# A change to a kernel

A Trainium2 kernel in raw Bass. Each change is traced through the code before it is run; then its result is given, and at the end why.

## The inputs

From the reference program:

~~~python
D_MODEL = 1024
BATCH = 1
SEQ = 256
DEPTH = 2
GROUP_WIDTH = D_MODEL // 4
N_GROUPS = 5
MIX_WIDTH = N_GROUPS * GROUP_WIDTH
POOL_WINDOWS = (2, 4, 8, 16)
POOL_CH = GROUP_WIDTH // len(POOL_WINDOWS)
CONV_WIDTH = 31
SHORT_CONV_WIDTH = 3
DIFF_HEADS = 4
DIFF_HEAD_DIM = GROUP_WIDTH // (2 * DIFF_HEADS)
MEM_HEADS = 4
MEM_HEAD_DIM = GROUP_WIDTH // MEM_HEADS
N_MEM = 256
Q_BLOCK = 128
PEER_HEADS = 8
PEER_N_KEYS = 128
PEER_N_EXPERTS = PEER_N_KEYS * PEER_N_KEYS
PEER_TOPK = 16
PEER_QUERY_DIM = 256
PEER_HALF = PEER_QUERY_DIM // 2
PEER_CHUNK = 128
EPS = 1e-6
IN_COLS = 10 * GROUP_WIDTH
IN_SPLITS = (GROUP_WIDTH, 3 * GROUP_WIDTH, 6 * GROUP_WIDTH, 9 * GROUP_WIDTH)
CHUNK = 64
N_MIXERS = 2
CONV_WIDTH_2 = 4
D_RNN = D_MODEL
LRU_BLOCKS = 8
LRU_BLOCK_W = D_RNN // LRU_BLOCKS
RG_C = 8.0
GDN_HEAD_DIM = 128
GDN_HEADS = max(4, D_MODEL // GDN_HEAD_DIM)
GDN_DK = GDN_HEAD_DIM
GDN_DV = GDN_HEAD_DIM
GDN_HK = GDN_HEADS * GDN_DK
GDN_HV = GDN_HEADS * GDN_DV
def setup_inputs(seed=0):
    out = dict(first_inputs(seed))
    for name, value in second_inputs(seed + 1).items():
        if name != "x":
            out[name + "_2"] = value
    return out
def setup_inputs(seed=0):
    import zlib
    import numpy as np
    out = dict(_drawn_inputs(seed))
    spreads = {}
    factors = {'conv_ln_g': 4.605,
     'conv_ln_b': 5.542,
     'diff_qk_norm': 3.674,
     'diff_subln': 5.76,
     'mem_norm': 3.932,
     'mem_qk_norm': 4.085,
     'norm_ffn': 7.346,
     'ada_b_2': 2.859,
     'norm_g_2': 7.913,
     'final_g_2': 8.646,
     'lru_conv_b_2': 8.0,
     'lru_gate_b_2': 24.492,
     'gdn_onorm_g_2': 32.459}
    for name, (base, spread) in spreads.items():
        noise = np.random.default_rng([zlib.crc32(name.encode()), seed]).standard_normal(out[name].shape)
        drawn = base * np.exp(spread * noise) if base else spread * noise
        out[name] = jnp.asarray(drawn.astype(out[name].dtype))
    for name, factor in factors.items():
        out[name] = (out[name] * factor).astype(out[name].dtype)
    return out
~~~

## The kernel

This version passes the check below. Parts that the changes do not touch are left out, as marked.

~~~python
import numpy as np
import concourse.bass as bass
from concourse import mybir
from contextlib import ExitStack
F32 = mybir.dt.float32
U32 = mybir.dt.uint32
F32R = mybir.dt.float32r
BF16 = mybir.dt.bfloat16
ALU = mybir.AluOpType
ACT = mybir.ActivationFunctionType
AX_X = mybir.AxisListType.X
P = 128
D = 1024
KD = D // P
T = 256
# ... lines 16 to 20 left out
NIN = 20
NPROJ = 24
KMIX = NGROUPS * GT
TAPS = 31
SHORT = 3
DH = 32
MH = 64
# ... lines 28 to 36 left out
WSIZE = KMIX * P
# ... lines 38 to 50 left out
C_PSCALE = C_QG + 4
# ... lines 52 to 54 left out
C_POOLW = C_LAM + 4 * DH
# ... lines 56 to 63 left out
NXC = X_DIST + NT * T
ORDER = [2, 3, 4, 5, 0, 1, 12, 13, 14, 15, 16, 17, 6, 7, 8, 9, 10, 11, 18, 19]
N_A, N_GATE, N_POOL, N_SH, N_SB, N_SC, N_Q, N_K, N_V, N_MQ, N_MK, N_MV = 0, 2, 4, 6, 8, 10, 12, 14, 16, 18, 20, 22
# ... lines 67 to 70 left out
N_OUT = NPROJ
N_WQ = N_OUT + KD
# ... lines 73 to 90 left out
DECODE_AT = {at + 4: h for at, h in CHOICE_AT.items()}
EXP_AT = {at + 2: h for at, h in DECODE_AT.items()}
GATES_AT = {at + 8: h for at, h in DECODE_AT.items()}
# ... lines 94 to 112 left out
    def range(self):
        low, high = min(self.nums), max(self.nums)
        assert high - low + 1 == len(self.nums)
        return range(low, high + 1)
class Region:
    def __init__(self, tensor, size):
        self.tensor, self.size, self.at = tensor, size, 0
    def __call__(self, *shape):
        n = int(np.prod(shape))
        view = self.tensor[:, self.at:self.at + n]
        self.at += n
        assert self.at <= self.size, (self.at, self.size)
# ... lines 125 to 131 left out
def first_block(nc, ctx, mem_, ins):
    nc_ps = mem_["ps"]
    xT, xr, big, wring, split, const, work = (mem_[k] for k in ("xT", "xr", "big", "wring", "split", "const", "work"))
# ... lines 135 to 149 left out
    xc = b(NXC)
# ... lines 151 to 167 left out
    inv = xc[:, X_INV:X_INV + GT * T].rearrange("p (a t) -> p a t", a=GT)
    dist = xc[:, X_DIST:X_DIST + NT * T].rearrange("p (a t) -> p a t", a=NT)
    small = b(256)
# ... lines 171 to 177 left out
    r.at = C_GROUP
# ... lines 179 to 200 left out
    r.at = KD * KD * P
# ... lines 202 to 205 left out
    rows_e = [r(ROW) for _ in range((XN_AT - r.at) // ROW)] + mem_["rows"]
# ... lines 207 to 211 left out
    sums_e = [ps_all[:, at:at + D] for at in (6 * 512, 4 * 512)]
    turns_e = [ps_all[:, at:at + D] for at in (0, 2 * 512)]
# ... lines 214 to 253 left out
        nc.vector.scalar_tensor_tensor(w_, w_, 1.0, cact, ALU.mult, ALU.mult, accum_out=cond[:, l, n:n + 1]).then_inc(s("ada_used"), 1)
    def transposes(pe, u):
# ... lines 256 to 260 left out
        for j in range(2 if u < 8 else 4):
            src = mix[:, u % 2, j * P:(j + 1) * P] if u < 8 else probs[:, u % 4, j // 2, (j % 2) * P:(j % 2 + 1) * P]
            last = nc.tensor.transpose(nc_ps[u % 2][:, j * P:(j + 1) * P], src, ident)
# ... lines 264 to 274 left out
    for l in range(LAYERS):
        with nc.Block() as block:
            @block.sync
            def _(sp):
                def load_ada(n):
                    if n >= ADA_SLOTS:
                        sp.wait_ge(s("ada_used"), n - ADA_SLOTS + 1)
                    sp.dma_start(ada[n % ADA_SLOTS], d_ada[l, n]).then_inc(s(f"ada_loaded{n % ADA_SLOTS}"), 16)
                sp.dma_start(par, d_par[l]).then_inc(s("par_loaded"), 16)
                for n in range(N_RING):
                    if n - WSLOTS in PARTED:
                        part_low_wait(sp, PARTED.index(n - WSLOTS))
                    elif n >= WSLOTS:
                        sp.wait_ge(s("w_used"), n - WSLOTS + 1)
                    src = w_source(l, n)
                    sp.dma_start(wring[:, n % WSLOTS, 0:src.shape[1]], src).then_inc(s(f"w_loaded{n % WSLOTS}"), 16)
                    if n == WSLOTS:
                        for m in WQ_AHEAD:
                            sp.dma_start(query_weights(m), d_wq[l, m]).then_inc(s("ahead_loaded"), 16)
                    if n == 0:
                        sp.dma_start(memT, d_mem).then_inc(s("mem_loaded"), 16)
                        sp.dma_start(xc, d_xc).then_inc(s("par_loaded"), 16)
                    if n == 8:
                        sp.wait_ge(s("memn_ready"), KD)
                        sp.dma_start(cact, d_c).then_inc(s("c_loaded"), 16)
# ... lines 300 to 302 left out
                    if n == N_OUT + WSLOTS - 1:
                        for j in range(ADA_SLOTS):
                            if j == 3:
                                sp.wait_ge(s("scores_ready"), 12)
                            if j == 5:
                                sp.wait_ge(s("turned"), 12)
                            load_ada(j)
                        sp.wait_ge(s("sum_diff"), 1)
                        sp.dma_start(sub[:, 0:PH], d_sub[l, 0].rearrange("p (m c) -> p m c", m=PH)).then_inc(s("sub_loaded"), 16)
                        sp.dma_start(sub[:, PH:], d_sub[l, 1].rearrange("p (m c) -> p m c", m=PH)).then_inc(s("sub_loaded"), 16)
            @block.tensor
            def _(pe):
# ... lines 315 to 317 left out
                def sums(out, src, tiles, columns=ones[:, 0:1]):
                    for tt in range(NT):
                        for i in range(tiles):
                            last = nc.tensor.matmul(out[:, tt], src[:, i, tt * P:(tt + 1) * P], columns,
# ... lines 322 to 327 left out
                def total(out, src, ready, first=0, tiles=KD, opened=True, closed=True):
                    for i in range(first, first + tiles):
                        if ready is not None:
                            pe.wait_ge(s(ready), i + 1)
                        last = nc.tensor.matmul(out, ones, src[:, i], start=(opened and i == first), stop=(closed and i == first + tiles - 1))
# ... lines 333 to 335 left out
                for n in range(NPROJ):
                    if n == NIN:
                        pe.wait_ge(s("memn_ready"), KD)
                    if n == N_CONV_MEAN:
# ... lines 340 to 342 left out
                        spread(nc_ps[6][:, T:2 * T], small[:, 4:6].rearrange("p (t c) -> p t c", t=NT)).then_inc(s("spread_mean"), 1)
# ... lines 344 to 349 left out
                    if n == N_CONV_VAR:
# ... lines 351 to 360 left out
                        spread(nc_ps[7][:, T:2 * T], small[:, 6:8].rearrange("p (t c) -> p t c", t=NT)).then_inc(s("spread_var"), 1)
                    src = xn if n < NIN else memn
                    if n not in PARTED:
                        wt = w_tile(n)[:, 0:D].rearrange("p (k c) -> p k c", k=KD)
# ... lines 365 to 375 left out
                    elif n in POSITION_MAJOR:
                        for tt in range(NT):
                            for k in range(KD):
                                last = nc.tensor.matmul(out[:, tt * P:(tt + 1) * P], src[:, k, tt * P:(tt + 1) * P], wt[:, k],
                                                        start=(k == 0), stop=(k == KD - 1))
                    else:
                        for k in range(KD):
                            if n == 0:
                                pe.wait_ge(s("xn_ready"), k + 1)
                            last = nc.tensor.matmul(out[:, 0:T], wt[:, k], src[:, k], start=(k == 0), stop=(k == KD - 1))
# ... lines 386 to 398 left out
                for u in range(12):
# ... lines 400 to 407 left out
                    for j in range(2):
                        if u < 8:
                            h, qt = u // 2, u % 2
                            rows = slice(DH * h, DH * (h + 1))
                            last = nc.tensor.matmul(out[:, j * T:(j + 1) * T], qk[rows, j, qt * P:(qt + 1) * P], qk[rows, 2 + j],
                                                    start=False, stop=True, skip_group_check=True)
                        else:
                            h = u - 8
                            rows = slice(MH * (h % 2), MH * (h % 2 + 1))
                            last = nc.tensor.matmul(out[:, j * T:(j + 1) * T], qk[rows, 4 + h // 2, j * P:(j + 1) * P],
                                                    qk[rows, 6 + h // 2], start=True, stop=True)
# ... lines 419 to 430 left out
                for a in range(2):
                    for h in range(HEADS):
                        rows = slice(MH * (h % 2), MH * (h % 2 + 1))
                        vt = proj[:, (N_V if a == 0 else N_MV) + h // 2]
                        for kt in range(NT):
                            last = nc.tensor.matmul(nc_ps[2 + a][rows, (h // 2) * T:(h // 2 + 1) * T],
# ... lines 437 to 463 left out
                for m in range(KD):
                    wt = w_tile(N_OUT + m)[:, 0:WSIZE].rearrange("p (k c) -> p k c", k=KMIX)
                    if m >= 4:
                        pe.wait_ge(s("out_added"), m - 3)
                    for i, k in enumerate(order):
                        if m == 0 and i % GT == 0:
                            pe.wait_ge(s("cat_ready"), i // (2 * GT) + 1)
                        last = nc.tensor.matmul(nc_ps[4 + m % 4][:, 0:T], wt[:, k], cat[:, k], start=(i == 0), stop=(i == KMIX - 1))
# ... lines 472 to 483 left out
                def query_tile(m):
# ... lines 485 to 488 left out
                    wt = query_weights(m).rearrange("p (k c) -> p k c", k=KD)
                    if m >= 4:
                        pe.wait_ge(s("query_kept"), m - 3)
                    for k in range(KD):
                        last = nc.tensor.matmul(query_bank(m), wt[:, k], xn[:, k], start=(k == 0), stop=(k == KD - 1))
# ... lines 494 to 497 left out
                def first_query(m, tt):
                    wt = w_tile(N_WQ + m)[:, 0:D].rearrange("p (k c) -> p k c", k=KD)
                    for k in range(KD):
                        if m == 0 and tt == 0:
                            pe.wait_ge(s("ffn_ready"), k + 1)
                        last = nc.tensor.matmul(first_query_bank(m, tt), wt[:, k], xn[:, k, tt * P:(tt + 1) * P],
# ... lines 504 to 559 left out
            def _(act):
                def root(src, dst, n, width, ready, done):
                    act.wait_ge(s(ready), 1)
                    nc.scalar.activation(dst, src, ACT.Sqrt, scale=1.0 / width, bias=eps).then_inc(s(done), 1)
                def squares(src, done, ready=None):
                    for k in range(KD):
                        if ready is not None:
                            act.wait_ge(s(ready), k + 1)
                        nc.scalar.activation(sq[:, k], src[:, k], ACT.Square).then_inc(s(done), 1)
# ... lines 569 to 581 left out
                for n in range(NPROJ):
                    if n == N_CONV_MEAN:
                        act.wait_ge(s("sum_conv"), 1)
                        nc.scalar.mul(small[:, 4:6], nc_ps[6][:, 0:2], 1.0 / GW).then_inc(s("mean_conv"), 1)
                    if n == N_CONV_VAR:
                        act.wait_ge(s("pool_out"), 1)
                        for i in range(GT):
                            last = nc.scalar.activation(cat[:, i], nc_ps[5][:, i * T:(i + 1) * T], ACT.Copy,
                                                        scale=par[:, C_PSCALE + i:C_PSCALE + i + 1])
                        last.then_inc(s("pool_kept"), 1)
                        root(nc_ps[7][:, 0:2], small[:, 6:8], 2, GW, "sum_var", "root_conv")
                        act.wait_ge(s("sum_qk"), 1)
                        qs = nc_ps[4][:, 0:NT * 24].rearrange("p (t c) -> p t c", t=NT)
                        rq = small[:, 16:16 + NT * 24].rearrange("p (t c) -> p t c", t=NT)
                        nc.scalar.activation(rq[:, :, 0:8], qs[:, :, 0:8], ACT.Sqrt, scale=1.0, bias=eps_dh)
                        nc.scalar.activation(rq[:, :, 8:16], qs[:, :, 8:16], ACT.Sqrt, scale=1.0 / DH, bias=eps)
                        nc.scalar.activation(rq[:, :, 16:20], qs[:, :, 16:20], ACT.Sqrt, scale=1.0, bias=eps_mh)
                        nc.scalar.activation(rq[:, :, 20:24], qs[:, :, 20:24], ACT.Sqrt, scale=1.0 / MH, bias=eps).then_inc(s("root_qk"), 1)
# ... lines 600 to 618 left out
                for i, g in enumerate((0, 3)):
                    last = nc.scalar.activation(rms_g[g], nc_ps[1][:, i * T:(i + 1) * T], ACT.Sqrt, scale=1.0 / GW, bias=eps)
                last.then_inc(s("root_early"), 1)
                act.wait_ge(s("conv_normed"), 1)
                for i in range(GT):
                    last = nc.scalar.activation(conv[:, 1, i], conv[:, 0, i], ACT.Silu, scale=par[:, C_LNG + i:C_LNG + i + 1],
# ... lines 625 to 627 left out
                nc.scalar.activation(small[:, 100:102], small[:, 102:104], ACT.Exp).then_inc(s("lam_exp"), 1)
                for u in range(12):
# ... lines 630 to 632 left out
                    for j in range(2):
                        c = 112 + 2 * (u % 4) + j
                        last = nc.scalar.activation(probs[:, u % 4, j], nc_ps[4 + u % 4][:, j * T:(j + 1) * T], ACT.Exp, bias=small[:, c:c + 1],
                                                    accum_out=small[:, 128 + 2 * u + j:129 + 2 * u + j])
# ... lines 637 to 653 left out
                nc.scalar.activation(small[:, 8:16], nc_ps[6][:, 0:8], ACT.Sqrt, scale=1.0 / MH, bias=eps).then_inc(s("root_sub"), 1)
                act.wait_ge(s("sum_late"), 1)
                for i, g in enumerate((1, 4)):
                    last = nc.scalar.activation(rms_g[g], nc_ps[1][:, i * T:(i + 1) * T], ACT.Sqrt, scale=1.0 / GW, bias=eps)
# ... lines 658 to 663 left out
                for tt in range(NT):
                    last = nc.scalar.activation(rstd_e[:, tt:tt + 1], nc_ps[2 + tt][:, 511:512], ACT.Sqrt, scale=1.0 / D, bias=eps)
# ... lines 666 to 678 left out
                def score_part(h, tt):
                    return nc.scalar.activation(score[:, h % 4, 2 * tt:2 * tt + 2],
                                                score_bank(h, tt).rearrange("p (a c) -> p a c", a=2),
                                                ACT.Copy, scale=rstd_e[:, tt:tt + 1])
# ... lines 683 to 689 left out
                def best_exp(h):
                    act.wait_ge(s("best_shifted"), h + 1)
                    nc.scalar.activation(ex[:, h], ex[:, h], ACT.Exp).then_inc(s("best_exp"), 1)
                def x_keep(tt):
                    act.wait_ge(s("x_turned"), tt + 1)
                    for c in range(2):
                        last = nc.scalar.activation(x_rows[:, tt, c * 512:(c + 1) * 512], sums_e[tt][:, c * 512:(c + 1) * 512],
                                                    ACT.Copy, scale=rstd_e[:, tt:tt + 1])
                    last.then_inc(s("x_kept"), 1)
                def weight(v):
# ... lines 700 to 706 left out
                    nc.scalar.activation(w, w, ACT.Copy, scale=gate[:, h, tt, a:a + 1]).then_inc(s("gated"), 1)
# ... lines 708 to 710 left out
                    nc.scalar.activation(diag[:, v % NDIAG], ident, ACT.Copy, scale=w).then_inc(s("diag_ready"), 1)
# ... lines 712 to 780 left out
            def _(dve):
# ... lines 782 to 785 left out
                def normed(dst, src, gain, rms_, ready, done):
                    dve.wait_ge(s(ready), 1)
                    for k in range(KD):
                        nc.vector.scalar_tensor_tensor(dst[:, k], src[:, k], gain[:, k:k + 1], rms_, ALU.mult, ALU.mult).then_inc(s(done), 1)
# ... lines 790 to 807 left out
                for j in range(2):
                    a = C_LAM + 2 * DH * j
                    link(nc.vector.tensor_tensor(small[:, 192:192 + DH], par[:, a:a + DH], par[:, a + DH:a + 2 * DH], ALU.mult))
                    link(nc.vector.reduce_sum(small[:, 102 + j:103 + j], small[:, 192:192 + DH], AX_X))
                dve.sem_inc(s("lam_sums"), 1)
# ... lines 813 to 815 left out
                for k in range(TAPS):
                    for i in range(GT):
# ... lines 818 to 823 left out
                        src = hpad[:, i, k:k + T]
                        if k == 0:
                            nc.vector.tensor_scalar(conv[:, 0, i], src, tap, None, ALU.mult).then_inc(s("conv_tap"), 1)
                        else:
                            dve.wait_ge(s("conv_tap"), GT * (k - 1) + i + 1)
                            nc.vector.scalar_tensor_tensor(conv[:, 0, i], src, tap, conv[:, 0, i], ALU.mult, ALU.add).then_inc(s("conv_tap"), 1)
                dve.wait_ge(s("conv_tap"), GT * TAPS)
                dve.sem_inc(s("conv_done"), 1)
                dve.wait_ge(s("short_in"), 1)
                for k in range(SHORT):
                    for i in range(GT):
                        tap = par[:, C_SCONV + i * SHORT + k:C_SCONV + i * SHORT + k + 1]
                        src = spad[:, i, k:k + T]
                        if k == 0:
                            last = nc.vector.tensor_scalar(cat[:, 3 * GT + i], src, tap, None, ALU.mult)
                        else:
                            last = nc.vector.scalar_tensor_tensor(cat[:, 3 * GT + i], src, tap, cat[:, 3 * GT + i], ALU.mult, ALU.add)
# ... lines 841 to 847 left out
                recip(small[:, 6:8], "root_conv", "rstd_conv")
# ... lines 849 to 853 left out
                link(nc.vector.reciprocal(small[:, 16:16 + NT * 24], small[:, 16:16 + NT * 24]))
                rq = small[:, 16:16 + NT * 24].rearrange("p (t c) -> p t c", t=NT)
# ... lines 856 to 862 left out
                for i in range(KD):
                    src = proj[:, N_Q + i] if i < 4 else proj[:, N_MQ + i - 4]
                    gain = par[:, C_QG + i // 2:C_QG + i // 2 + 1]
                    last = nc.vector.scalar_tensor_tensor(qk[:, i], src, gain, nc_ps[4 + i // 2][:, (i % 2) * T:(i % 2 + 1) * T],
# ... lines 867 to 869 left out
                link(nc.vector.tensor_tensor(small[:, 104:105], small[:, 101:102], small[:, 100:101], ALU.subtract))
                link(nc.vector.tensor_tensor(small[:, 104:105], small[:, 104:105], par[:, C_LINIT:C_LINIT + 1], ALU.subtract))
                def maxima(u):
# ... lines 873 to 875 left out
                    nc.vector.tensor_reduce(small[:, 112 + 2 * (u % 4):114 + 2 * (u % 4)], nc_ps[4 + u % 4][:, :].rearrange("p (j k) -> p j k", j=2),
                                            AX_X, ALU.max, negate=True).then_inc(s("max_ready"), 1)
                def combine(u):
                    dve.wait_ge(s("exp_ready"), u + 1)
                    z = small[:, 128 + 2 * u:130 + 2 * u]
                    link(nc.vector.reciprocal(z, z))
                    if u < 8:
                        if u >= 2:
                            dve.wait_ge(s("turned"), u - 1)
                        link(nc.vector.tensor_tensor(z[:, 1:2], z[:, 1:2], small[:, 104:105], ALU.mult))
# ... lines 886 to 903 left out
                link(nc.vector.reciprocal(small[:, 8:16], small[:, 8:16]))
                for tt in range(NT):
                    last = nc.vector.tensor_copy(rexp[:, tt, 0:2].rearrange("p k (h c) -> p (k h) c", h=2),
                                                 small[:, 8 + 4 * tt:12 + 4 * tt].unsqueeze(2).broadcast_to([P, 4, MH]))
                last.then_inc(s("rstd_sub"), 1)
                link(nc.vector.tensor_tensor(small[:, 105:106], par[:, C_SUBLN:C_SUBLN + 1], par[:, C_LINIT + 1:C_LINIT + 2], ALU.mult))
                dve.wait_ge(s("spread_sub"), 1)
                for i in range(GT):
                    last = nc.vector.scalar_tensor_tensor(cat[:, 2 * GT + i], cat[:, 2 * GT + i], small[:, 105:106],
# ... lines 913 to 932 left out
                def choose(a, b):
# ... lines 934 to 955 left out
                    if a is not None and at_a[-1] == NT - 1:
                        dve.sem_inc(s("score_used"), 1)
# ... lines 958 to 990 left out
                def gates(h):
                    dve.wait_ge(s("best_exp"), h + 1)
                    link(nc.vector.reduce_sum(gsum[:, h], ex[:, h], AX_X))
                    link(nc.vector.reciprocal(gsum[:, h], gsum[:, h]))
                    nc.vector.tensor_tensor(gate[:, h], ex[:, h], gsum[:, h].unsqueeze(2).broadcast_to([P, NT, TOPK]), ALU.mult).then_inc(s("gates_ready"), 1)
# ... lines 996 to 1004 left out
                def out_add(tt):
                    dve.wait_ge(s("peer_turned"), tt + 1)
                    at = xT[:, :, tt * P:(tt + 1) * P]
                    link(nc.vector.tensor_tensor(at, at, turns_e[tt].rearrange("p (a t) -> p a t", a=KD), ALU.add))
                choose((0, (0,)), None)
                choose(None, (0, (0,)))
                decode(0, (0,))
                choose((0, (1,)), None)
                choose((1, (0, 1)), (0, (1,)))
                decode(0, (1,))
                gates(0)
                for v in range(UNITS):
                    dot(v)
                    if v in CHOICE_AT:
                        h = CHOICE_AT[v]
                        choose((h + 1, (0, 1)) if h + 1 < PH else None, (h, (0, 1)))
                    if v in DECODE_AT:
                        decode(DECODE_AT[v], (0, 1))
                    if v in GATES_AT:
                        gates(GATES_AT[v])
                    if v == ADD_FIRST_AT:
                        out_add(0)
                out_add(1)
        nc.all_engine_barrier(sems_to_clear=s.range())
LH = 8
CTAPS = 4
RG_C = 8.0
R2 = 5
NPAIR = LH * NT
GRP = 4
LEVELS = (1, 2, 4, 8, 16, 32, 64)
KBANKS = ((4, 5, 6), (7, 0, 1))
Q_NORM = 0
Q_FINAL = Q_NORM + 2 * KD
Q_ADAB = Q_FINAL + KD
Q_LCW = Q_ADAB + 2 * 3 * KD
Q_LCB = Q_LCW + LH * CTAPS
Q_LGB = Q_LCB + LH
Q_LAM = Q_LGB + 2 * LH
Q_GCW = Q_LAM + LH
Q_ONORM = Q_GCW + 3 * LH * CTAPS
Q_ALOG = Q_ONORM + 1
Q_DT = Q_ALOG + LH
NPAR2 = Q_DT + LH
M_TRI, M_LEVEL = 0, P
NMASK = P + len(LEVELS) * P
def softplus_in(nc, dve, link, s, z, w):
    link(nc.vector.tensor_scalar(w[0], z, -1.0, None, ALU.mult))
    link(nc.vector.tensor_tensor(w[0], w[0], z, ALU.min))
    dve.sem_inc(s("sp_in"), 1)
def softplus_out(nc, dve, link, s, out, z, w):
    dve.wait_ge(s("sp_exp"), 1)
    link(nc.vector.tensor_scalar(w[1], w[0], 2.0, None, ALU.add))
    link(nc.vector.reciprocal(w[1], w[1]))
    link(nc.vector.tensor_tensor(w[1], w[1], w[0], ALU.mult))
    link(nc.vector.tensor_tensor(w[2], w[1], w[1], ALU.mult))
    link(nc.vector.tensor_scalar(w[3], w[2], 1.0 / 19, 1.0 / 17, ALU.mult, ALU.add))
    for n in (15, 13, 11, 9, 7, 5, 3, 1):
        link(nc.vector.tensor_tensor(w[3], w[3], w[2], ALU.mult))
        link(nc.vector.tensor_scalar(w[3], w[3], 1.0 / n, None, ALU.add))
    link(nc.vector.tensor_tensor(w[3], w[3], w[1], ALU.mult))
    link(nc.vector.tensor_scalar(w[1], z, 0.0, None, ALU.max))
    link(nc.vector.scalar_tensor_tensor(out, w[3], 2.0, w[1], ALU.mult, ALU.add))
def lru_layer(nc, ctx, m, d_in, d_gate, d_out, d_par):
    ps, xT, big, const, par, cond, ring, split, xr = (m[k] for k in ("ps", "xT", "big", "const", "par2", "cond", "ring2", "split", "xr"))
    s = Sems(nc, ctx, "r_")
    ones, ident, eps = const[:, K_ONES:K_ONES + P], const[:, K_IDENT:K_IDENT + P], const[:, K_EPS:K_EPS + 1]
    b = Region(big, NK * T)
    sq = b(KD, T)
    xn = b(KD, T)
    xpad = b(LH, T + CTAPS - 1)
    xc = b(LH, T)
    zs = b(LH, T)
    rt = b(LH, T)
    it = b(LH, T)
    at = b(LH, T)
    th = b(LH, T)
    hs = b(LH, T)
    rms = b(T)
    small = b(128)
    sp = small[:, 8:16]
# ... lines 1086 to 1093 stand in the diff
        @block.sync
# ... lines 1095 to 1105 stand in the diff
            def tile_of(n):
                pe.wait_ge(s(f"loaded{n % R2}"), 16 * (n // R2 + 1))
                return ring[n % R2].rearrange("p (k c) -> p k c", k=KD)
            def gates(n):
# ... lines 1110 to 1119 stand in the diff
                    pe.wait_ge(s("kept"), n - 3)
                if n < FIRST:
                    wt = tile_of(n)
                    for k in range(KD):
                        pe.wait_ge(s("xn_ready"), k + 1)
                        last = nc.tensor.matmul(ps[n % 4][:, 0:T], wt[:, k], xn[:, k], start=(k == 0), stop=(k == KD - 1))
# ... lines 1126 to 1137 stand in the diff
                    pe.wait_ge(s("x_added"), mm - 3)
                for k in range(KD):
                    if mm == 0 and k % (LH // 2) == 0:
                        pe.wait_ge(s("y_ready"), k // (LH // 2) + 1)
                    last = nc.tensor.matmul(ps[mm % 4][:, 0:T], wt[:, k], hs[:, k], start=(k == 0), stop=(k == KD - 1))
                last.then_inc(s("used"), 1)
        @block.scalar
        def _(act):
            norm_act(nc, act, s, ps[4][:, 0:T], sq, xT, rms, eps)
            modulate_act(nc, act, s, xn, cd)
            for n in range(FIRST, FIRST + SPLITS):
                chunk_high(nc, act, s, split, ring, n, FIRST)
            act.wait_ge(s("sp_in"), 1)
            nc.scalar.activation(w4[0], w4[0], ACT.Exp).then_inc(s("sp_exp"), 1)
            act.wait_ge(s("pads"), 1)
            def gates_keep(n):
                for g in range(2):
                    i = 2 * n + g
                    act.wait_ge(s("gates"), i + 1)
# ... lines 1157 to 1162 stand in the diff
                    tap = Q_LCW + n * CTAPS + CTAPS - 1
                    nc.scalar.activation(xc[:, n], ps[n % 4][:, 0:T], ACT.Identity, scale=par[:, tap:tap + 1],
                                         bias=par[:, Q_LCB + n:Q_LCB + n + 1]).then_inc(s("kept"), 1)
                else:
# ... lines 1167 to 1180 stand in the diff
                nc.scalar.activation(th[:, v], th[:, v], ACT.Sqrt).then_inc(s("mult_ready"), 1)
            for i in range(2):
                v = slice(i * (LH // 2), (i + 1) * (LH // 2))
                nc.scalar.activation(zs[:, v], zs[:, v], ACT.Silu).then_inc(s("z_ready"), 1)
        @block.gpsimd
        def _(pool):
            nc.gpsimd.memset(xpad[:, :, 0:CTAPS - 1], 0.0).then_inc(s("pads"), 1)
            for i in range(2):
                v = slice(i * (LH // 2), (i + 1) * (LH // 2))
                pool.wait_ge(s("gates_kept"), (i + 1) * LH)
                nc.gpsimd.tensor_tensor(it[:, v], it[:, v], xc[:, v], ALU.mult).then_inc(s("ix_ready"), 1)
        @block.vector
        def _(dve):
            link = Link(dve, s("dve_link"))
            dve.wait_ge(s("par_loaded"), 16)
            link(nc.vector.tensor_tensor(cond[:, :, :], cond[:, :, :], par[:, Q_ADAB:Q_ADAB + 6 * KD].rearrange("p (l c) -> p l c", l=2), ALU.add))
            dve.sem_inc(s("cond_ready"), 1)
            norm_dve(nc, dve, link, s, rms, xT, xn, gain, par[:, Q_NORM:Q_NORM + KD], cd)
            x_parts(nc, dve, s, xr, xn)
            link(nc.vector.tensor_scalar(small[:, 24:32], par[:, Q_LAM:Q_LAM + LH], -1.0, None, ALU.mult))
            softplus_in(nc, dve, link, s, small[:, 24:32], w4)
            for n in range(FIRST, NIN2):
# ... lines 1203 to 1212 stand in the diff
                dve.wait_ge(s("a_ready"), n + 2)
                v = slice(n, n + 2)
                link(nc.vector.tensor_tensor(hs[:, v], at[:, v], at[:, v], ALU.mult))
                nc.vector.scalar_tensor_tensor(flat(th[:, v]), flat(hs[:, v]), 1.0, flat(th[:, v]), ALU.add, ALU.mult).then_inc(s("m2_ready"), 1)
            for i, v in enumerate(halves):
                dve.wait_ge(s("mult_ready"), i + 1)
                dve.wait_ge(s("ix_ready"), i + 1)
                link(nc.vector.tensor_tensor(th[:, v], th[:, v], it[:, v], ALU.mult))
                for n in range(i * HL, (i + 1) * HL):
                    last = nc.vector.tensor_tensor_scan(hs[:, n], at[:, n], th[:, n], 0.0, ALU.mult, ALU.add)
                link(last)
                dve.wait_ge(s("z_ready"), i + 1)
                nc.vector.tensor_tensor(hs[:, v], hs[:, v], zs[:, v], ALU.mult).then_inc(s("y_ready"), 1)
            for mm in range(KD):
                dve.wait_ge(s("used"), N_O + mm + 1)
                nc.vector.scalar_tensor_tensor(xT[:, mm], ps[mm % 4][:, 0:T], cd[:, 2 * KD + mm:2 * KD + mm + 1], xT[:, mm],
                                               ALU.mult, ALU.add).then_inc(s("x_added"), 1)
    nc.all_engine_barrier(sems_to_clear=s.range())
def flat(v):
    return v.rearrange("p a b -> p (a b)")
def causal_conv(nc, dve, s, n0, src, dst, par, at):
    dve.wait_ge(s("kept"), n0 + 2)
    taps = CTAPS - 1
    for j in range(taps):
        for n in (n0, n0 + 1):
            tap = par[:, at + n * CTAPS + j:at + n * CTAPS + j + 1]
            if j > 0:
                dve.wait_ge(s("convolved_tap"), n0 * taps + 2 * j + (n - n0) - 1)
            nc.vector.scalar_tensor_tensor(dst[:, n], src[:, n, j:j + T], tap, dst[:, n], ALU.mult, ALU.add).then_inc(s("convolved_tap"), 1)
    for i in range(2):
        dve.wait_ge(s("convolved_tap"), (n0 + 2) * taps - 1 + i)
        dve.sem_inc(s("convolved"), 1)
def chunk_high(nc, act, s, split, ring, n, first=0):
    act.wait_ge(s(f"loaded{n % R2}"), 16 * (n // R2 + 1))
    if n - first >= SPLITS:
        act.wait_ge(s("used"), n - SPLITS + 1)
    nc.scalar.copy(split[:, n % SPLITS, 0], ring[n % R2]).then_inc(s("hi_done"), 1)
def chunk_low(nc, dve, s, split, ring, n, first=0):
    dve.wait_ge(s("hi_done"), n - first + 1)
    nc.vector.tensor_tensor(split[:, n % SPLITS, 1], ring[n % R2], split[:, n % SPLITS, 0].bitcast(F32), ALU.subtract).then_inc(s("lo_done"), 1)
def chunk_product(nc, pe, s, out, split, xr, n, first=0):
    pe.wait_ge(s("lo_done"), n - first + 1)
    for k in range(KD):
        if n == first:
            pe.wait_ge(s("x_parts"), k + 1)
        for a, x in ((0, 0), (0, 1), (1, 0)):
            last = nc.tensor.matmul(out, split[:, n % SPLITS, a, k * P:(k + 1) * P], xr[:, x, k],
                                    start=(k == 0 and a == 0 and x == 0), stop=(k == KD - 1 and a == 1))
    return last
def x_parts(nc, dve, s, xr, xn):
    for k in range(KD):
        dve.wait_ge(s("xn_ready"), k + 1)
        nc.vector.tensor_copy(xr[:, 0, k], xn[:, k]).then_inc(s("x_high"), 1)
    for k in range(KD):
        dve.wait_ge(s("x_high"), k + 1)
        nc.vector.tensor_tensor(xr[:, 1, k], xn[:, k], xr[:, 0, k].bitcast(F32), ALU.subtract).then_inc(s("x_parts"), 1)
def norm_pe(nc, pe, s, out, sq, ones):
    for k in range(KD):
        pe.wait_ge(s("sq_x"), k + 1)
        last = nc.tensor.matmul(out, ones, sq[:, k], start=(k == 0), stop=(k == KD - 1))
    last.then_inc(s("sum_x"), 1)
def norm_act(nc, act, s, total, sq, xT, rms, eps):
    for k in range(KD):
        nc.scalar.activation(sq[:, k], xT[:, k], ACT.Square).then_inc(s("sq_x"), 1)
    act.wait_ge(s("sum_x"), 1)
    nc.scalar.activation(rms, total, ACT.Sqrt, scale=1.0 / D, bias=eps).then_inc(s("root_x"), 1)
def modulate_act(nc, act, s, xn, cd):
    act.wait_ge(s("cond_ready"), 1)
    for k in range(KD):
        act.wait_ge(s("scaled"), k + 1)
        nc.scalar.activation(xn[:, k], xn[:, k], ACT.Identity, bias=cd[:, k:k + 1]).then_inc(s("xn_ready"), 1)
def norm_dve(nc, dve, link, s, rms, xT, dst, gain, g, cd):
    link(nc.vector.scalar_tensor_tensor(gain, cd[:, KD:2 * KD], 1.0, g, ALU.add, ALU.mult))
    dve.wait_ge(s("root_x"), 1)
    link(nc.vector.reciprocal(rms, rms))
    for k in range(KD):
        nc.vector.scalar_tensor_tensor(dst[:, k], xT[:, k], gain[:, k:k + 1], rms, ALU.mult, ALU.mult).then_inc(s("scaled"), 1)
def gdn_layer(nc, ctx, m, d_in, d_ab, d_out, d_mask, out):
    ps, xT, big, const, par, cond, ring, split, xr = (m[k] for k in ("ps", "xT", "big", "const", "par2", "cond", "ring2", "split", "xr"))
    s = Sems(nc, ctx, "g_")
# ... lines 1293 to 1296 left out
    at_pad = b.at
    pad = b(3 * LH, T + CTAPS - 1)
    end_pad = b.at
# ... lines 1300 to 1302 left out
    b2.at = at_pad
# ... lines 1304 to 1318 left out
    small = m["small2"]
# ... lines 1320 to 1323 left out
    def cols(i):
        return small[:, 16 * i:16 * (i + 1)].rearrange("p (t h) -> p t h", t=NT)
    ab, bb, gg, gc, rk, rq, rb, gl, kb_s, kd_s = (cols(i) for i in range(1, 11))
    w4 = [small[:, 176 + 16 * j:192 + 16 * j].rearrange("p (t h) -> p t h", t=NT) for j in range(4)]
    gain = small[:, 240:248]
# ... lines 1329 to 1333 left out
    NQ = 4 * LH
# ... lines 1335 to 1338 left out
    with nc.Block() as block:
        @block.sync
        def _(sy):
            sy.dma_start(wab, d_ab.rearrange("p (k c) -> p k c", k=KD)).then_inc(s("ab_loaded"), 16)
            for n in range(N_END):
                if n >= R2:
                    sy.wait_ge(s("lo_done" if n - R2 < NQ else "used"), n - R2 + 1)
                src = d_in[n] if n < NQ else d_out[n - NQ]
                sy.dma_start(ring[n % R2], src).then_inc(s(f"loaded{n % R2}"), 16)
                if n == R2 - 1:
                    sy.dma_start(mask, d_mask).then_inc(s("mask_loaded"), 16)
            for k in range(KD):
                sy.wait_ge(s("scaled"), KD + k + 1)
                sy.dma_start(out[:, k], xn[:, k]).then_inc(s("stored"), 16)
            sy.wait_ge(s("stored"), 16 * KD)
        @block.tensor
        def _(pe):
            def tile_of(n):
                pe.wait_ge(s(f"loaded{n % R2}"), 16 * (n // R2 + 1))
                return ring[n % R2].rearrange("p (k c) -> p k c", k=KD)
# ... lines 1359 to 1369 left out
            for n in range(NQ):
                if n >= 4:
                    pe.wait_ge(s("kept"), n - 3)
                chunk_product(nc, pe, s, ps[n % 4][:, 0:T], split, xr, n).then_inc(s("used"), 1)
# ... lines 1374 to 1386 left out
            pe.wait_ge(s("kept"), NQ)
# ... lines 1388 to 1393 left out
            for q in range(NG):
                kk, rows, kq = (ps[i] for i in KBANKS[q % 2])
# ... lines 1396 to 1400 left out
                for j in range(GRP):
# ... lines 1402 to 1404 left out
                    last = nc.tensor.matmul(rows[:, j * P:(j + 1) * P], rb[:, tt, h:h + 1].broadcast_to([P, P]), ident, start=True, stop=True)
# ... lines 1406 to 1498 left out
            for mm in range(KD):
                wt = tile_of(NQ + mm)
                if mm >= 4:
                    pe.wait_ge(s("x_added"), mm - 3)
                for k in range(KD):
                    last = nc.tensor.matmul(ps[4 + mm % 4][:, 0:T], wt[:, k], oT[:, k], start=(k == 0), stop=(k == KD - 1))
                last.then_inc(s("used"), 1)
# ... lines 1506 to 1509 left out
        def _(act):
# ... lines 1511 to 1515 left out
            nc.scalar.activation(w4[0], w4[0], ACT.Exp).then_inc(s("sp_exp"), 1)
            nc.scalar.activation(small[:, 248:256], par[:, Q_ALOG:Q_ALOG + LH], ACT.Exp).then_inc(s("alog_exp"), 1)
# ... lines 1518 to 1521 left out
            for n in range(NQ):
                act.wait_ge(s("used"), n + 1)
                if n < 3 * LH:
                    nc.scalar.copy(pad[:, n, CTAPS - 1:], ps[n % 4][:, 0:T])
                    tap = Q_GCW + n * CTAPS + CTAPS - 1
                    nc.scalar.activation(qkv[:, n], ps[n % 4][:, 0:T], ACT.Copy, scale=par[:, tap:tap + 1]).then_inc(s("kept"), 1)
                else:
                    nc.scalar.activation(zs[:, n - 3 * LH], ps[n % 4][:, 0:T], ACT.Silu).then_inc(s("kept"), 1)
# ... lines 1530 to 1545 left out
            nc.scalar.activation(gl, gl, ACT.Exp)
            nc.scalar.activation(kb_s, gc, ACT.Exp).then_inc(s("gl_exp"), 1)
            for q in range(NG):
                act.wait_ge(s("dec_in"), q + 1)
                nc.scalar.activation(grp(dec, q), grp(dec, q), ACT.Exp)
                for j in range(2):
                    h = 2 * q + j
                    last = nc.scalar.activation(eg[:, h], ps[q][:, (2 * j + 1) * P:(2 * j + 2) * P], ACT.Exp)
                last.then_inc(s("dec_ready"), 1)
            for q in range(NG):
                act.wait_ge(s("kv_turned"), q + 1)
                for j in range(GRP):
# ... lines 1558 to 1561 left out
                    kk, scale = (kdec, kd_s) if tt == 0 else (kbg, kb_s)
                    last = nc.scalar.activation(kk[:, h], ps[2 * (q % 2)][:, j * P:(j + 1) * P], ACT.Copy, scale=scale[:, tt, h:h + 1])
# ... lines 1564 to 1578 left out
            for q in range(NG):
                act.wait_ge(s("o_done"), q + 1)
                src = ps[q][:, :].rearrange("p (h t) -> p h t", h=2)
                nc.scalar.copy(oT[:, 2 * q:2 * q + 2], src)
                last = nc.scalar.activation(osq[:, 2 * q:2 * q + 2], src, ACT.Square)
# ... lines 1584 to 1590 left out
            nc.scalar.activation(rms, ps[0][:, 0:T], ACT.Sqrt, scale=1.0 / D, bias=eps).then_inc(s("root_f"), 1)
# ... lines 1592 to 1606 left out
        def _(dve):
            link = Link(dve, s("dve_link"))
            dve.sem_inc(s("cond_ready"), 1)
# ... lines 1610 to 1618 left out
            dve.sem_inc(s("ab_kept"), 1)
            softplus_in(nc, dve, link, s, ab, w4)
            for n in range(2, NQ):
# ... lines 1622 to 1624 left out
                if n == 3 * LH + 2:
                    softplus_out(nc, dve, link, s, gg, ab, w4)
                    dve.wait_ge(s("alog_exp"), 1)
                    for tt in range(NT):
                        last = nc.vector.scalar_tensor_tensor(gg[:, tt], gg[:, tt], -1.0, small[:, 248:256], ALU.mult, ALU.mult)
# ... lines 1630 to 1645 left out
            dve.sem_inc(s("gl_in"), 1)
# ... lines 1647 to 1654 left out
            dve.sem_inc(s("kb_ready"), 1)
            for q in range(NG):
                dve.wait_ge(s("dec_ready"), q + 1)
                dve.sem_inc(s("g_used"), 1)
# ... lines 1659 to 1664 left out
                dve.sem_inc(s("aT_ready"), 1)
                dve.sem_inc(s("kk_used"), 1)
# ... lines 1667 to 1671 left out
                dve.sem_inc(s("kq_used"), 1)
# ... lines 1673 to 1702 left out
            dve.sem_inc(s("ms_in"), 1)
# ... lines 1704 to 1712 left out
            for mm in range(KD):
                dve.wait_ge(s("used"), NQ + mm + 1)
# ... lines 1715 to 1721 left out
def build(nc, a, out):
    ctx = ExitStack()
    with ctx:
        def sb(name, size, dt=F32):
            return ctx.enter_context(nc.sbuf_tensor(name, [P, size], dt))
        m = {"big": sb("big", NK * T), "wring_": sb("weight_ring", WSLOTS * WSIZE + P * 2), "const": sb("constants", NKEEP),
             "work": sb("work", 4 * T), "xT_": sb("x_t", KD * T)}
        m["wring"] = m["wring_"][:, 0:WSLOTS * WSIZE].rearrange("p (s c) -> p s c", s=WSLOTS)
        m["xr"] = sb("x_parts", 2 * KD * T, F32R)[:, :].rearrange("p (a k t) -> p a k t", a=2, k=KD)
        m["rows"] = [sb(f"expert_rows{i}", ROW)[:, :] for i in range(2)]
# ... lines 1732 to 1742 left out
        with nc.Block() as block:
            @block.sync
            def _(sp):
                sp.dma_start(m["xT"], a["x"]).then_inc(loaded, 16)
                sp.dma_start(m["const"][:, 0:NCONST], a["const"]).then_inc(loaded, 16)
                sp.wait_ge(loaded, 32)
        with ExitStack() as part:
            first_block(nc, part, m, [a[k] for k in ("w_in", "w_kv", "w_out", "wq", "sub", "par", "xc", "mem", "experts", "ada", "c")])
# ... lines 1751 to 1762 left out
def constants():
# ... lines 1764 to 1772 left out
    for g, w in enumerate(POOL_WINDOWS):
        n = np.clip(t + w // 2, 0, T) - np.clip(t - w // 2, 0, T)
        rows = slice(64 * (g % 2), 64 * (g % 2 + 1))
        x[rows, X_INV + (g // 2) * T:X_INV + (g // 2 + 1) * T] = 1.0 / n
# ... lines 1777 to 1779 left out
def layout(i):
# ... lines 1781 to 1785 left out
    a["const"], a["xc"] = constants()
# ... lines 1787 to 1799 left out
    for name, at, taps in (("conv_dw", C_CONV, TAPS), ("sconv_w", C_SCONV, SHORT)):
        w = f[name].transpose(0, 2, 1).reshape(L, GT, P, taps).transpose(0, 2, 1, 3)
        p[:, :, at:at + GT * taps] = w.reshape(L, P, GT * taps)
# ... lines 1803 to 1814 left out
    for g in range(4):
        rows = slice(64 * (g % 2), 64 * (g % 2 + 1))
        at = C_POOLW + (g // 2) * P + 64 * (g % 2)
        p[:, rows, at:at + 64] = f["pool_w"][:, g]
# ... lines 1819 to 1862 left out
~~~

## The check

Each version is built for the chip and then run in the instruction-level simulator with its race detector on. The run must end, and the outputs must be finite and agree with the reference within bounds. A version can fail by a data race, a semaphore race, a deadlock, NaN or inf, wrong values, a read of memory that it has not written, or a refusal by the build. The simulator fills memory that was never written with NaN and refuses most reads of bytes that still belong to an earlier tile.

## Change 1, to the kernel above

~~~diff
--- before.py
+++ after.py
@@ -1086,8 +1086,9 @@
     w4 = [small[:, 32 + 8 * j:40 + 8 * j] for j in range(4)]
     gain = small[:, 64:72]
     NIN2 = 2 * LH
-    N_G, N_O = NIN2, NIN2 + 2
-    FIRST = 2
+    N_O = NIN2
+    FIRST, GATES_AT, RATES_AT = 2, 6, 14
+    gate_w = m["rows"][0].rearrange("p (g k c) -> p g k c", g=2, k=KD)
     N_END = N_O + KD
     cd = cond[:, 0]
     with nc.Block() as block:
@@ -1095,11 +1096,14 @@
         def _(sy):
             sy.dma_start(par, d_par).then_inc(s("par_loaded"), 16)
             for n in range(N_END):
+                if n == 4:
+                    for g in range(2):
+                        sy.dma_start(gate_w[:, g], d_gate[g].rearrange("p (k c) -> p k c", k=KD)).then_inc(s("gate_loaded"), 16)
                 if FIRST <= n - R2 < NIN2:
                     sy.wait_ge(s("lo_done"), n - R2 - FIRST + 1)
                 elif n >= R2:
                     sy.wait_ge(s("used"), n - R2 + 1)
-                src = d_in[n] if n < N_G else d_gate[n - N_G] if n < N_O else d_out[n - N_O]
+                src = d_in[n] if n < N_O else d_out[n - N_O]
                 sy.dma_start(ring[n % R2], src).then_inc(s(f"loaded{n % R2}"), 16)
         @block.tensor
         def _(pe):
@@ -1110,10 +1114,11 @@
                 pe.wait_ge(s("convolved"), n + 1)
                 for g in range(2):
                     i = 2 * n + g
-                    wt = tile_of(N_G + g)
+                    if i == 0:
+                        pe.wait_ge(s("gate_loaded"), 32)
                     if i >= 4:
                         pe.wait_ge(s("gates_kept"), i - 3)
-                    nc.tensor.matmul(ps[4 + i % 4][:, 0:T], wt[:, n], xc[:, n], start=True, stop=True).then_inc(s("gates"), 1)
+                    nc.tensor.matmul(ps[4 + i % 4][:, 0:T], gate_w[:, g, n], xc[:, n], start=True, stop=True).then_inc(s("gates"), 1)
             norm_pe(nc, pe, s, ps[4][:, 0:T], sq, ones)
             for n in range(NIN2):
                 if n >= 4:
@@ -1126,12 +1131,9 @@
                     last.then_inc(s("used"), 1)
                 else:
                     chunk_product(nc, pe, s, ps[n % 4][:, 0:T], split, xr, n, FIRST).then_inc(s("used"), 1)
-                if n >= LH + 1:
-                    gates(n - LH - 1)
-            gates(LH - 1)
+                if GATES_AT <= n < GATES_AT + LH:
+                    gates(n - GATES_AT)
             pe.wait_ge(s("kept"), NIN2)
-            pe.wait_ge(s("gates"), 2 * LH)
-            pe.sem_inc(s("used"), 2)
             for mm in range(KD):
                 wt = tile_of(N_O + mm)
                 if mm >= 4:
@@ -1157,6 +1159,12 @@
                     nc.scalar.activation((rt, it)[g][:, n], ps[4 + i % 4][:, 0:T], ACT.Sigmoid,
                                          bias=par[:, Q_LGB + g * LH + n:Q_LGB + g * LH + n + 1]).then_inc(s("gates_kept"), 1)
             for n in range(NIN2):
+                if n == RATES_AT:
+                    act.wait_ge(s("sp_ready"), 1)
+                    act.wait_ge(s("gates_kept"), 2 * LH)
+                    for i in range(LH):
+                        nc.scalar.activation(at[:, i], rt[:, i], ACT.Exp, scale=small[:, 8 + i:9 + i])
+                        nc.scalar.activation(th[:, i], rt[:, i], ACT.Tanh, scale=small[:, 16 + i:17 + i]).then_inc(s("a_ready"), 1)
                 act.wait_ge(s("used"), n + 1)
                 if n < LH:
                     nc.scalar.copy(xpad[:, n, CTAPS - 1:], ps[n % 4][:, 0:T])
@@ -1167,14 +1175,8 @@
                     nc.scalar.copy(zs[:, n - LH], ps[n % 4][:, 0:T]).then_inc(s("kept"), 1)
                 if FIRST + SPLITS <= n + SPLITS < NIN2:
                     chunk_high(nc, act, s, split, ring, n + SPLITS, FIRST)
-                if n >= LH + 1:
-                    gates_keep(n - LH - 1)
-            gates_keep(LH - 1)
-            act.wait_ge(s("sp_ready"), 1)
-            act.wait_ge(s("gates_kept"), 2 * LH)
-            for n in range(LH):
-                nc.scalar.activation(at[:, n], rt[:, n], ACT.Exp, scale=small[:, 8 + n:9 + n])
-                nc.scalar.activation(th[:, n], rt[:, n], ACT.Tanh, scale=small[:, 16 + n:17 + n]).then_inc(s("a_ready"), 1)
+                if GATES_AT <= n < GATES_AT + LH:
+                    gates_keep(n - GATES_AT)
             for i in range(2):
                 v = slice(i * (LH // 2), (i + 1) * (LH // 2))
                 act.wait_ge(s("m2_ready"), (i + 1) * (LH // 4))
@@ -1203,10 +1205,11 @@
                 chunk_low(nc, dve, s, split, ring, n, FIRST)
                 if n >= 4 and n % 2 == 0 and n - 4 < LH:
                     causal_conv(nc, dve, s, n - 4, xpad, xc, par, Q_LCW)
-            softplus_out(nc, dve, link, s, sp, small[:, 24:32], w4)
-            link(nc.vector.tensor_scalar(small[:, 16:24], sp, RG_C, None, ALU.mult))
-            link(nc.vector.tensor_scalar(sp, sp, -RG_C, None, ALU.mult))
-            dve.sem_inc(s("sp_ready"), 1)
+                if n == RATES_AT - 2:
+                    softplus_out(nc, dve, link, s, sp, small[:, 24:32], w4)
+                    link(nc.vector.tensor_scalar(small[:, 16:24], sp, RG_C, None, ALU.mult))
+                    link(nc.vector.tensor_scalar(sp, sp, -RG_C, None, ALU.mult))
+                    dve.sem_inc(s("sp_ready"), 1)
             HL = LH // 2
             halves = [slice(i * HL, (i + 1) * HL) for i in range(2)]
             for n in range(0, LH, 2):
~~~

### Trace

1. Hunks in order.
 - Setup: `N_G` goes, `N_O = NIN2` (16, was 18), `GATES_AT, RATES_AT = 6, 14`, and `gate_w` becomes a view of `m["rows"][0]`.
 - Sync: two gate DMAs at n == 4 on `gate_loaded`; the ring no longer carries gate tiles.
 - PE `gates`: waits `gate_loaded` 32 and takes its stationary operand from `gate_w[:, g, n]`, banks 4 to 7.
 - PE loop: `gates(n - 6)` for n = 6..13; the trailing `gates`, the wait on `gates` and `sem_inc(s("used"), 2)` go.
 - ACT: the rates block (`at`, `th`, `a_ready`) moves to the head of trip 14.
 - ACT: `gates_keep(n - 6)` in trips 6..13.
 - DVE: `softplus_out` and `sp_ready` move to trip 12.

2. New bytes. `m["rows"]` is `sb(f"expert_rows{i}", ROW)` in F32, a tensor in the outer context, separate from `big`. The view needs 2·8·128 = 2048 elements. The value of `ROW` is left out, as are the lines that build `ring2`, `par2` and the calls. With `ROW` = 2048 (an expert's two D-wide rows would give that), c = 128 and the DMA shapes match `d_gate[g]` viewed as [P, 8, 128]. No printed line contradicts that. The operand was an F32 SBUF tile in `ring` and is again an F32 SBUF tile, so the matmul remains legal.

3. Can the DMA overwrite expert rows still in use? `first_block` ends each layer with `nc.all_engine_barrier(sems_to_clear=s.range())`, ahead of this layer's block. The gate DMAs write once and nothing printed in this layer writes `rows` again. That orders the earlier compute readers; consumers of the gathers must have waited for them before reading.

4. Is 32 a sound wait on two DMAs? The Trainium skill's DMA page says intermediate values prove nothing and only a full increment shows that the data has landed. Here the total possible is 16 + 16 = 32, so 32 requires every part of both transfers. Only `i == 0` waits; the other gates follow on the same PE queue behind that wait. The DMAs are issued before ring load 4, with no preceding wait that depends on a gate.

5. Ring reuse, R2 = 5, N_END = 24.
 - n = 5, 6: `used` ≥ 1, 2, given by PE's plain products 0 and 1.
 - n = 7: 2 <= 2 < 16, `lo_done` ≥ 1, the low part of chunk 2.
 - n = 16: n - R2 = 11, `lo_done` ≥ 10; n = 20: n - R2 = 15, `lo_done` ≥ 14, and trips 2..15 give exactly 14.
 - n = 21: `used` ≥ 17; n = 23: `used` ≥ 19.
 
 `used` is 16 after the inputs, then 17 after mm = 0, so the removed bump of 2 would now be wrong and its absence is right. DVE waits `N_O + mm + 1` = 17 + mm, matching. `tile_of(16)` waits for slot 1, 16·4 = 64, from loads 1, 6, 11, 16. Good.

6. Does PE's `gates(0)` at trip 6 hang on the convolution? It needs `convolved` ≥ 1. DVE runs `causal_conv` with n0 = 0 at trip 4 after `chunk_low(4)`, needing `kept` ≥ 2 from ACT trips 0 and 1. PE's product 6 itself waits `lo_done` ≥ 5, which is DVE trip 6, later than that convolution. At trip 8, `gates(2)` needs `convolved` ≥ 3 from DVE trip 6, before `chunk_low(7)`. At trip 12, `gates(6)` needs 7, from DVE trip 10, with `kept` ≥ 8 from ACT trip 7. No cycle.

7. ACT against PE. ACT trip n emits `chunk_high(n + SPLITS)` before `gates_keep(n - 6)`. Trip 6 waits `gates` 1 and 2, which PE issues after product 6; chunk 6 was split at an earlier ACT trip for any SPLITS ≥ 1, whose value is left out. Its `used` wait, n - SPLITS + 1, is the one the same ACT trip already passed. Bank reuse: i = 4 in `gates(2)` waits `gates_kept` ≥ 1, from ACT trip 6; i = 15 at PE trip 13 waits ≥ 12, complete after `gates_keep(5)` in ACT trip 11. PE's own `kept` wait at 13 is 10, from ACT trip 9. These all look backwards.

8. Could the rates at ACT trip 14 stall the chain? `sp_ready` comes from DVE trip 12, which needs `hi_done` 11 for chunk 12 and `sp_exp`, incremented by ACT before its loop. `gates_kept` 16 comes from trip 13, which needs `gates` 16 from PE trip 13. Chunks 14 and 15 are split no later than ACT trip 13, before the rates block. PE products 14 and 15 need `kept` 11 and 12. The block is therefore not upstream of itself.

9. Moved data. `rt` is read after the wait on `gates_kept` 2·LH, which covers ACT's own writes. `small` 8:24 is written by linked DVE instructions before `dve.sem_inc(s("sp_ready"), 1)`; `w4` is 32:64, the `z` operand 24:32 and `gain` 64:72, so none overlaps. Chunk work between `softplus_in` and `softplus_out` leaves `w4` alone. `at` and `th` have their own regions from `b`, and DVE first reads them after `a_ready`, so an earlier write meets no old reader. DVE's update of `th` follows `a_ready` n + 2.

10. PSUM banks. `norm_pe` leaves its total in `ps[4]`; ACT reads it before `root_x`, and PE reaches `gates(0)` only through `xn_ready` and `x_parts`, which follow that read. Gates use banks 4..7 while projections and outputs use 0..3, and `pe.wait_ge(s("kept"), NIN2)` still drains banks 0..3 before the outputs. ACT reads each gate bank after its own `gates` increment, and PE returns to it after the matching `gates_kept`. The dropped PE wait on `gates` protected ring tiles that no longer exist there.

11. Pool: `gates_kept` ≥ 8 means heads 0..3, both g, since ACT increments in that order; it then writes `it[0:4]` while ACT fills heads 4..7. It reads `xc[0:4]`, whose taps ended before the matching `convolved`. Disjoint and ordered. The local `GATES_AT` shadows the module's dictionary only inside this function.

12. The riskiest access is the gate matmul's read of `gate_w`, closed by `pe.wait_ge(s("gate_loaded"), 32)` behind the previous layer's barrier. The remaining doubt is the unprinted size of `ROW` and any unseen alias of `rows`. The renumbered `used` counts and the interleaved waits agree, so the forecast is a pass.

Verdict before the run: it passes the check (chance of passing: 87 in 100).

### Result

The version failed with a data race.

~~~text
RaceCondition: Single-core race (core 0)
READ(big) without proper synchronization with prior op WRITE(big) which is Activation instruction #1991, but this READ is only synchronized with Activation instructions through #1990.
Prior Instruction I-15036 : ACT TensorCopy wait:S[r_used]>=15 out=[dt.float32@big_set+9752:[[32768, 128], [1, 256]]] in=[dt.float32@banks_set+1024:[[4096, 128], [1, 256]]]  update:S[r_kept]++1
Current Instruction I-15044 : ACT Activation out=[dt.float32@big_set+9240:[[32768, 128], [1, 1024]]] in=[dt.float32@big_set+9240:[[32768, 128], [1, 1024]], 0, 1, 0] func=ActivationFunctionType.Silu  update:S[r_z_ready]++1
~~~

## Trying a fix

The READ is the second `Silu`: 9240 is `zs[4]`, since `zs` starts at 2048 + 2048 + 2072 + 2048 = 8216, and 1024 elements cover `zs[4:8]`. The WRITE, #1991, at 9752 is `zs[6]`, copied in trip 14 after `r_used` 15. Before, `gates_kept` 2·LH followed every trip and covered these copies. Moving that wait to the head of trip 14 leaves the copies of trips 14 and 15 behind it. `m2_ready` 4 rests on the eight `a_ready`, which also precede them. Queue order on ACT does not make the data visible, so `zs[7]` has the same slip. A repair needs a wait covering both copies: `kept` reaches NIN2 exactly there. Before the final loop it covers both halves and leaves the rates early.

~~~diff
--- before.py
+++ after.py
@@ -1178,4 +1178,5 @@
                 if GATES_AT <= n < GATES_AT + LH:
                     gates_keep(n - GATES_AT)
+            act.wait_ge(s("kept"), NIN2)
             for i in range(2):
                 v = slice(i * (LH // 2), (i + 1) * (LH // 2))
~~~

Each of the 16 ACT trips raises `kept` once, so the wait is satisfiable and follows its last producer on the same queue; no deadlock arises, and no increment goes uncounted. It orders all eight `zs` copies before either `Silu`. `rt` keeps its `gates_kept` wait and `th` its `m2_ready` wait. What remains is a second fault hidden by this one, perhaps in an unprinted alias of `rows`; the printed orderings make a pass likely. Chance of passing: 90 in 100.

The patched version passed the check.

The run confirms that the added wait closes the race, and no second fault showed in the simulator; the patched version was not run on a chip. The patch cures the fault and keeps the change whole. It sits ahead of the Sqrt loop, so the Sqrts and the first half's Silu also wait for the last copies, which they do not need. Placed just before the second half's `Silu`, the same wait would cover `zs[6]` and `zs[7]` without that.

## Why change 1 failed

The message's rule decides: an ACT read of an ACT write needs a wait or an explicit drain ordered after it. Formerly the last increment that the `gates_kept` wait counted came from `gates_keep(LH - 1)` behind the loop, after every copy. The change also puts that increment in trip 13, so even a `gates_kept` wait left behind the loop would not cover the copies of trips 14 and 15.

On a chip the harm is unclear: the Trainium skill's VectorE page shows stale same-engine reads without a semaphore, but on VectorE one intervening op removed them. Here Sqrts and a Silu intervene on ACT. Not run.

The trace in hindsight. Step 9 is true of `rt` but stops short. It closed "`rt` is read after the wait on `gates_kept` 2·LH, which covers ACT's own writes", but never asked what else that wait had covered at its old place. `zs` was visited by no step, though the Silu that reads it is printed and the copies are in the diff's context. Listing the ACT writes that now come after the moved wait, and looking for a later wait behind each, would have shown the gap. Step 12's pass fell with it.

The recounts of `used`, `lo_done`, `convolved` and the gate banks hold.

To carry over. When a wait, or the increment that it counts, moves earlier on an engine's queue, list that engine's own writes that now come after either, and for each later use of them that leaned on that wait find another wait ordered behind the write.
